# A change to a kernel

A Trainium2 kernel in raw Bass. Each change is traced through the code before it is run; then its result is given, and at the end why.

## The inputs

From the reference program:

~~~python
D_MODEL = 1024
BATCH = 1
SEQ = 1024
DEPTH = 1
HEAD_DIM = 64
N_Q_HEADS = D_MODEL // HEAD_DIM
N_KV_HEADS = 2
GQA_GROUP = N_Q_HEADS // N_KV_HEADS
WINDOW = 128
ATTN_WIDTH = N_Q_HEADS * HEAD_DIM
KV_WIDTH = N_KV_HEADS * HEAD_DIM
N_BUCKETS = 32
MAX_DISTANCE = 128
SGU_WIDTH = D_MODEL
SGU_GROUPS = 8
SGU_GROUP_DIM = SGU_WIDTH // SGU_GROUPS
CHUNK = 128
N_BRANCHES = 2
EPS = 1e-6
NEG_INF = -1e30
SPLITS = (ATTN_WIDTH, KV_WIDTH, KV_WIDTH, ATTN_WIDTH, SGU_WIDTH, SGU_WIDTH, SGU_WIDTH, D_MODEL, D_MODEL)
IN_COLS = 2 * ATTN_WIDTH + 2 * KV_WIDTH + 3 * SGU_WIDTH + N_BRANCHES * D_MODEL
kernel_name = "hybrid_swa_sink_gmlp_gated_block"
_drawn_inputs = setup_inputs
def setup_inputs(seed: int = 0) -> dict:
    key = jax.random.key(seed)
    ks = jax.random.split(key, 16)
    f32 = jnp.float32
    nrm = lambda k, shape, s: jax.random.normal(k, shape, f32) * s
    return {
        "x": nrm(ks[0], (BATCH, SEQ, D_MODEL), 1.0),
        "rel_bias": nrm(ks[1], (N_BUCKETS, N_Q_HEADS), 0.5),
        "pre_norm": 1.0 + nrm(ks[2], (DEPTH, D_MODEL), 0.05),
        "post_norm": 1.0 + nrm(ks[3], (DEPTH, D_MODEL), 0.05),
        "w_in": nrm(ks[4], (DEPTH, D_MODEL, IN_COLS), D_MODEL ** -0.5),
        "sinks": nrm(ks[5], (DEPTH, N_Q_HEADS), 0.5),
        "sgu_ln_g": 1.0 + nrm(ks[6], (DEPTH, SGU_WIDTH), 0.05),
        "sgu_ln_b": nrm(ks[7], (DEPTH, SGU_WIDTH), 0.02),
        "w_spatial": nrm(ks[8], (DEPTH, SGU_GROUPS, CHUNK, CHUNK), CHUNK ** -0.5),
        "b_spatial": 1.0 + nrm(ks[9], (DEPTH, SGU_GROUPS, CHUNK), 0.1),
        "w_branch_a": nrm(ks[10], (DEPTH, ATTN_WIDTH, D_MODEL), ATTN_WIDTH ** -0.5),
        "w_branch_b": nrm(ks[11], (DEPTH, SGU_WIDTH, D_MODEL), SGU_WIDTH ** -0.5),
        "w_out": nrm(ks[12], (DEPTH, D_MODEL, D_MODEL), D_MODEL ** -0.5),
    }
def setup_inputs(seed=0):
    import zlib
    import numpy as np
    out = dict(_drawn_inputs(seed))
    spreads = {}
    factors = {'sinks': 8.0, 'sgu_ln_g': 2.929, 'sgu_ln_b': 7.314}
    for name, (base, spread) in spreads.items():
        noise = np.random.default_rng([zlib.crc32(name.encode()), seed]).standard_normal(out[name].shape)
        drawn = base * np.exp(spread * noise) if base else spread * noise
        out[name] = __import__('jax').numpy.asarray(drawn.astype(out[name].dtype))
    for name, factor in factors.items():
        out[name] = (out[name] * factor).astype(out[name].dtype)
    return out
~~~

## The kernel

This version passes the check below. Parts that the changes do not touch are left out, as marked.

~~~python
import numpy as np
import concourse.bass as bass
from concourse import mybir
from contextlib import ExitStack
P = 128
D_MODEL = 1024
SEQ = 1024
HEAD_DIM = 64
N_HEADS = D_MODEL // HEAD_DIM
N_KV = 2
KT = D_MODEL // P
NT = SEQ // P
# ... lines 13 to 18 left out
PAIRS = N_HEADS // 2
PAIRS_PER_KV = PAIRS // N_KV
Q_COL = 0
K_COL = Q_COL + D_MODEL
V_COL = K_COL + N_KV * HEAD_DIM
GA_COL = V_COL + N_KV * HEAD_DIM
# ... lines 25 to 33 left out
N_YA = N_ATT + 3 * PAIRS
# ... lines 35 to 37 left out
def bucket_runs():
    dist = np.arange(WINDOW)
    exact = N_BUCKETS // 2
    large = exact + (np.log(np.maximum(dist, exact) / exact)
                     / np.log(MAX_DISTANCE / exact) * (N_BUCKETS - exact)).astype(np.int32)
    bucket = np.where(dist < exact, dist, np.minimum(large, N_BUCKETS - 1))
    return [(int(b), int(np.argmax(bucket == b)), int(np.sum(bucket <= b))) for b in np.unique(bucket)]
class Chain:
    def __init__(self, eng, sem):
        self.eng, self.sem, self.base, self.k = eng, sem, 0, 0
    def link(self, ins):
        self.k += 1
        ins.then_inc(self.sem, 1)
        self.eng.wait_ge(self.sem, self.base + self.k)
    def at(self, base):
        self.base, self.k = base, 0
def build(nc, x, rel_bias, pre_norm, post_norm, w_in, sinks, sgu_ln_g, sgu_ln_b,
# ... lines 55 to 69 left out
    with ExitStack() as ctx:
        def sb(name, shape, dt=f32, scope=ctx):
            return scope.enter_context(nc.sbuf_tensor(name, shape, dt))
        def sem(name):
            return ctx.enter_context(nc.semaphore(name))
        ht_hi = sb("ht_hi", [P, KT * SEQ], f32r)
        ht_lo = sb("ht_lo", [P, KT * SEQ], f32r)
        g_hi = sb("g_hi", [P, KT * SEQ], f32r)
        g_lo = sb("g_lo", [P, KT * SEQ], f32r)
        raw = [sb(f"raw{b}", [P, 1024]) for b in range(2)]
        w_hi = [sb(f"w_hi{b}", [P, 1024], f32r) for b in range(2)]
        w_lo = [sb(f"w_lo{b}", [P, 1024], f32r) for b in range(2)]
        buf_t = sb("buf_t", [P, SEQ])
        buf_a = sb("buf_a", [P, SEQ])
# ... lines 84 to 89 stand in the diff
        msq = sb("msq", [P, 2])
        rstd = sb("rstd", [P, 2])
        bn6 = sb("bn6", [P, 12])
        mean_var = sb("mean_var", [P, 2])
        var_eps = sb("var_eps", [P, 1])
        ln_rstd = sb("ln_rstd", [P, 1])
        sink_b = sb("sink_b", [P, N_HEADS])
        sink_p = sb("sink_p", [P, 2])
        row_max = sb("row_max", [P, 2 * NT])
# ... lines 99 to 103 left out
        inv_den = sb("inv_den", [P, 2 * NT])
# ... lines 105 to 110 left out
            lnb_b = sb("lnb_b", [P, D_MODEL], f32, s0)
            bs_b = sb("bs_b", [P, KT * P], f32, s0)
            mix_b = [sb(f"mix_b{b}", [P, KT * P], f32, s0) for b in range(2)]
            vn_hi = sb("vn_hi", [P, D_MODEL], f32r, s0)
            vn_lo = sb("vn_lo", [P, D_MODEL], f32r, s0)
            ws_st = sb("ws_st", [P, KT * 2 * P], f32r, s0)
        with ExitStack() as s1:
            k_hi = sb("k_hi", [P, N_KV * SEQ], f32r, s1)
# ... lines 119 to 128 stand in the diff
            wo_lo = sb("wo_lo", [P, KT * HALF], f32r, s2)
            x_r = [sb(f"x_r{b}", [P, D_MODEL], f32, s2) for b in range(2)]
# ... lines 131 to 137 stand in the diff
        acc_free = [sem(f"acc_free{b}") for b in range(2)]
        x_in = [sem(f"x_in{b}") for b in range(2)]
        pre_in, ln_in, bs_in, wsp_in = sem("pre_in"), sem("ln_in"), sem("bs_in"), sem("wsp_in")
        rel_in, sink_in, bias_out, skew_out = sem("rel_in"), sem("sink_in"), sem("bias_out"), sem("skew_out")
        bias_made = sem("bias_made")
        const_ok, wsp_ok = sem("const_ok"), sem("wsp_ok")
        ssq_ok, msq_ok, rstd_ok, h_ok = sem("ssq_ok"), sem("msq_ok"), sem("rstd_ok"), sem("h_ok")
        tr_done = sem("tr_done")
# ... lines 146 to 148 left out
        vb_lo_dve, vb_lo_pool = sem("vb_lo_dve"), sem("vb_lo_pool")
        wsh_ok, wsl_ok = sem("wsh_ok"), sem("wsl_ok")
        vg_ok, var_ok, lnr_ok, vn_ok = sem("vg_ok"), sem("var_ok"), sem("lnr_ok"), sem("vn_ok")
        vnh_ok, vnl_ok = sem("vnh_ok"), sem("vnl_ok")
        mix_done, mix_lo_out, mix_ok, mix_biased = sem("mix_done"), sem("mix_lo_out"), sem("mix_ok"), sem("mix_biased")
        mix_out = [sem(f"mix_out{b}") for b in range(2)]
        mix_in, gelu_ok, gate_t_ok, um_ok, prod_ok = sem("mix_in"), sem("gelu_ok"), sem("gate_t_ok"), sem("um_ok"), sem("prod_ok")
        ghi_ok, g_ready = sem("ghi_ok"), sem("g_ready")
# ... lines 157 to 167 stand in the diff
        sigr_in, accr_in, mrg_ok, mhi_ok = sem("sigr_in"), sem("accr_in"), sem("mrg_ok"), sem("mhi_ok")
        post_in, xr_in = sem("post_in"), [sem(f"xr_in{b}") for b in range(2)]
        mt_hi, mt_lo = sem("mt_hi"), sem("mt_lo")
        osq_ok, oms_ok, ors_ok, y_ok = sem("osq_ok"), sem("oms_ok"), sem("ors_ok"), sem("y_ok")
        y_out = [sem(f"y_out{b}") for b in range(2)]
        wo_in = [sem(f"wo_in{b}") for b in range(2)]
        wo_lo_dve, half_done, yw_ok, ssum_ok = sem("wo_lo_dve"), sem("half_done"), sem("yw_ok"), sem("ssum_ok")
        dve_own, pool_own, waited = sem("dve_own"), sem("pool_own"), sem("waited")
        block = ctx.enter_context(nc.Block())
        def stand_alone(eng):
            eng.sem_inc(waited, 1)
# ... lines 179 to 204 left out
        def _(sp):
            def load_raw(n, b, src, col):
                sp.wait_ge(hi_done, n - 1)
                stand_alone(sp)
                sp.wait_ge(lo_done, n - 1)
                stand_alone(sp)
# ... lines 211 to 218 left out
            def copy_h(t, b):
                sp.wait_ge(hs_lo, t + 1)
                stand_alone(sp)
# ... lines 222 to 240 left out
            def spill_mix(t, b):
                sp.wait_ge(mix_biased, t + 1)
                stand_alone(sp)
# ... lines 244 to 290 left out
            def load_pair(p, i, r, last):
# ... lines 292 to 295 left out
                    sp.dma_start(bias_t[:, :].rearrange("p (h j) -> p h j", h=2),
                                 bass.AP(skew_d, p * (2 * P * BIAS_ROW) + (P - 1),
                                         [[BIAS_ROW - 1, P], [P * BIAS_ROW, 2], [1, 2 * P]])).then_inc(bias_in, 16)
                    if not last:
                        load_raw(n + 3, 1 - r, w_in_t, Q_COL + (p + 1) * P)
            with sp.Fori(0, PAIRS // 2 - 1) as i:
                for r in range(2):
                    load_pair(2 * i + r, i, r, False)
            for r in range(2):
                load_pair(PAIRS - 2 + r, PAIRS // 2 - 1, r, r == 1)
# ... lines 306 to 331 left out
            def store_last():
                for hf in range(2):
                    sp.wait_ge(y_ok, NT + hf)
                    cols = slice(hf * HALF, (hf + 1) * HALF)
# ... lines 336 to 348 left out
        def _(pe):
# ... lines 350 to 358 left out
            def run(ops):
                last = None
                for o, l, r, a, z in ops:
                    last = nc.tensor.matmul(o, l, r, start=a, stop=z, skip_group_check=True)
# ... lines 363 to 369 left out
            def transpose_h(t, b):
                pe.wait_ge(h_ok, t + 1)
                for k in range(KT):
                    last = nc.tensor.transpose(ps_t[:, k * P:(k + 1) * P], x_b[b][:, k * P:(k + 1) * P], ident[:, :])
                last.then_inc(tr_done, 1)
            def mix(t):
# ... lines 376 to 378 left out
                for g in range(KT):
                    c = slice(g * P, (g + 1) * P)
                    o = (ps_m, ps_t)[g // 4][:, g % 4 * 2 * P:(g % 4 + 1) * 2 * P]
                    nc.tensor.matmul(o, vn_hi[:, c], ws_st[:, g * 2 * P:(g + 1) * 2 * P], start=True, stop=False,
                                     skip_group_check=True)
                    last = nc.tensor.matmul(o[:, 0:P], vn_lo[:, c], ws_st[:, g * 2 * P:g * 2 * P + P], start=False, stop=True,
                                            skip_group_check=True)
# ... lines 386 to 406 left out
            def warm_up(n):
                for _ in range(n):
                    nc.tensor.transpose(ps_m[:, 0:P], ident[:, :], ident[:, :])
# ... lines 410 to 421 left out
            for g in range(KT):
                c = slice(g * P, (g + 1) * P)
                last = nc.tensor.transpose(ps_m[:, c], buf_b[:, c], ident[:, :])
# ... lines 425 to 450 left out
            for t in range(NT):
                last = nc.tensor.transpose(ps_m[:, t * P:(t + 1) * P], buf_b[:, t * P:(t + 1) * P], ident[:, :])
            last.then_inc(vt_done, 1)
            run(ops[12:]).then_inc(unit_done, 1)
            def pair(kv, p, i, c, r, final=False):
                q_rows = half(c, i, 6) + 1
                def scores(blk):
                    s = 8 * p + blk
                    if blk == 0:
                        pe.wait_ge(acc_free[r], q_rows)
                    pe.wait_ge(scores_used, s + 1)
                    lo = P if blk == 0 else 0
                    kc = kv * SEQ + (blk - 1) * P
                    for h in range(2):
                        for kbuf, a in ((k_hi, True), (k_lo, False)):
                            last = nc.tensor.matmul(ps_s[:, h * 256 + lo:(h + 1) * 256], q_st[h][:, blk * P:(blk + 1) * P],
                                                    kbuf[:, kc + lo:kc + 256], start=a, stop=not a, skip_group_check=True)
                    last.then_inc(scores_ok, 1)
                def transpose_p(blk):
                    s = 8 * p + blk
                    pe.wait_ge(prob_ok, s + 1)
# ... lines 472 to 495 stand in the diff
                def start_ya(j):
                    start_unit(N_YA + j, half(N_YA), j)
                    if j == 0:
                        pe.wait_ge(g_ready, 2 * KT - 1)
                ops_a = products(1 - r, w_hi[1 - r], w_lo[1 - r], ht_hi, ht_lo)
                ops_m = products(r, w_hi[r], w_lo[r], ht_hi, ht_lo)
                beside = [(lambda: start_unit(n0 + 1, half(c + 1, i, 6), 1 - r), ops_a, True),
                          (lambda: start_unit(n0 + 2, half(c + 2, i, 6), r), ops_m, True)]
                if final:
                    ya = [products(j, w_hi[j], w_lo[j], g_hi, g_lo) for j in range(2)]
                    beside += [(lambda: start_ya(0), ya[0][:-6], False), (lambda: start_ya(1), ya[1][:28], False),
# ... lines 507 to 513 stand in the diff
                        start()
# ... lines 515 to 522 stand in the diff
                                scores(k)
                        last = run([op])
                        m += 1
                    if ends:
                        last.then_inc(unit_done, 1)
            pe.wait_ge(klo_ok, 1)
            with pe.Fori(0, PAIRS_PER_KV // 2) as i:
                for r in range(2):
                    pair(0, 2 * i + r, i, N_ATT + 3 * r, r)
            with pe.Fori(PAIRS_PER_KV // 2, PAIRS // 2 - 1) as i:
                for r in range(2):
                    pair(1, 2 * i + r, i, N_ATT + 3 * r, r)
            for r in range(2):
                pair(1, PAIRS - 2 + r, PAIRS // 2 - 1, N_ATT + 3 * r, r, final=(r == 1))
# ... lines 537 to 539 left out
            def out_half(t, b, hf, ks=range(KT), first=False):
                rh, rl = ((wo_hi, wo_lo) if hf == 0 else (g_hi[:, 0:KT * HALF], g_hi[:, KT * HALF:2 * KT * HALF]))
                for k in ks:
                    if first and k % 2 == 0:
                        wait_wo(pe, 4 * hf + k // 2)
                    for l, r, kind in ((w_hi[b], rh, 0), (w_hi[b], rl, 1), (w_lo[b], rh, 2)):
                        last = nc.tensor.matmul(acc[b][:, hf * HALF:(hf + 1) * HALF], l[:, k * P:(k + 1) * P],
                                                r[:, k * HALF:(k + 1) * HALF], start=(k == 0 and kind == 0),
                                                stop=(k == KT - 1 and kind == 2), skip_group_check=True)
# ... lines 549 to 554 left out
            out_half(0, 0, 0, range(KT - 1), first=True)
# ... lines 556 to 561 left out
            out_half(0, 0, 1, first=True).then_inc(unit_done, 1)
# ... lines 563 to 576 left out
        def _(act):
            def split_hi(n, hn, b, dst=None):
                act.wait_ge(raw_in[b], 16 * (hn + 1 - N_U // 2))
                act.wait_ge(unit_done, n - 1)
                nc.scalar.activation(w_hi[b][:, :] if dst is None else dst, raw[b][:, :], ACT.Copy).then_inc(hi_done, 1)
            def vb_hi(k):
                act.wait_ge(vb_in[k % 4], 16 * (k // 4 + 1))
                nc.scalar.activation(tile(g_hi, k), land[k % 4][:, :], ACT.Copy).then_inc(hi_done, 1)
# ... lines 585 to 587 left out
            def h_hi(t, n_tr, b):
                act.wait_ge(tr_done, n_tr)
                nc.scalar.activation(w_hi[b][:, :], ps_t[:, :], ACT.Copy).then_inc(hs_hi, 1)
# ... lines 591 to 593 left out
            def mix_copy(t, ht, b):
                act.wait_ge(mix_done, t + 1)
                act.wait_ge(mix_out[b], 16 * (ht + 1))
                for q, ps in enumerate((ps_m, ps_t)):
                    last = nc.scalar.activation(mix_b[b][:, q * HALF:(q + 1) * HALF].rearrange("p (g t) -> p g t", g=4),
                                                ps[:, :].rearrange("p (g x t) -> p g x t", g=4, x=2)[:, :, 1, :], ACT.Copy)
                last.then_inc(mix_lo_out, 1)
            def vn_split(t, b):
                act.wait_ge(vn_ok, t + 1)
                nc.scalar.activation(vn_hi[:, :], v_buf[b][:, :], ACT.Copy).then_inc(vnh_ok, 1)
# ... lines 604 to 617 left out
            nc.scalar.activation(ws4[:, :, 0, :], ps_m[:, :].rearrange("p (g t) -> p g t", g=KT), ACT.Copy).then_inc(wsh_ok, 1)
# ... lines 619 to 621 left out
            def step(t, ht, b, mixes=True):
# ... lines 623 to 631 left out
            step(1, 0, 1, mixes=False)
            step(2, 0, 0)
            with act.Fori(1, NT // 2 - 1) as i:
                for b in (1, 0):
                    step(2 * i + 2 - b, i, b)
# ... lines 637 to 648 left out
            with act.Fori(0, KT) as g:
# ... lines 650 to 655 left out
                nc.scalar.activation(buf_t[:, :], acc[1][:, :], ACT.Tanh, scale=0.5).then_inc(gate_t_ok, 1)
                split_hi(n + 3, half(N_U + 3, g, 2), 1)
                act.wait_ge(prod_ok, g + 1)
                nc.scalar.activation(tile(g_hi, g), buf_t[:, :], ACT.Copy).then_inc(ghi_ok, 1)
            act.wait_ge(g_ready, KT)
            with act.Fori(0, KT) as j:
# ... lines 662 to 664 left out
                nc.scalar.activation(buf_t[:, :], acc[0][:, :], ACT.Tanh, scale=0.5).then_inc(acc_free[0], 1)
# ... lines 666 to 671 left out
            nc.scalar.activation(buf_a[:, :], acc[0][:, :], ACT.Copy).then_inc(acc_free[0], 1)
            split_hi(N_ATT, half(N_ATT), 0)
            act.wait_ge(acc_free[0], half(N_KVU) + 1)
            for kv in range(N_KV):
                rows = slice(kv * HEAD_DIM, (kv + 1) * HEAD_DIM)
                for hf in range(2):
                    last = nc.scalar.activation(k_hi[hf * HEAD_DIM:(hf + 1) * HEAD_DIM, kv * SEQ:(kv + 1) * SEQ],
                                                buf_a[rows, :], ACT.Copy)
            last.then_inc(khi_ok, 1)
            act.wait_ge(unit_done, N_KVU + 2)
            nc.scalar.activation(buf_b[:, :], acc[1][:, :], ACT.Copy).then_inc(acc_free[1], 1)
            split_hi(N_ATT + 1, half(N_ATT + 1), 1)
            def q_split(p, n0, hn, r):
                act.wait_ge(unit_done, n0 + 1)
                nc.scalar.activation(q_st[0][0:64, :], acc[r][0:64, :], ACT.Copy).then_inc(q_hi_ok, 1)
                nc.scalar.activation(q_st[1][64:128, :], acc[r][64:128, :], ACT.Copy).then_inc(q_hi_ok, 1)
                split_hi(n0 + 2, hn, r)
            act.wait_ge(vt_done, 1)
            for kv in range(N_KV):
                last = nc.scalar.activation(
                    v_st[:, :].rearrange("p (v t x d) -> p v t x d", v=N_KV, t=NT, x=2)[:, kv, :, 0, :],
                    ps_m[:, :].rearrange("p (t v d) -> p t v d", t=NT, v=N_KV)[:, :, kv, :], ACT.Copy)
            last.then_inc(vhi_ok, 1)
# ... lines 695 to 703 stand in the diff
                            act.wait_ge(oadd_ok, gg - 1)
                        o = ps_m[:, (g % 2) * 512:(g % 2 + 1) * 512]
                        nc.scalar.activation(o_tmp[g % 2][0:64, :], o[64:128, 0:256], ACT.Copy)
                        nc.scalar.activation(o_tmp[g % 2][64:128, :], o[0:64, 256:512], ACT.Copy).then_inc(otmp_ok, 1)
                    if k == 3:
# ... lines 709 to 739 stand in the diff
                act.wait_ge(og_ok, p + 1)
                nc.scalar.activation(tile(g_hi, p), buf_b[:, :], ACT.Copy).then_inc(ghi_ok, 1)
                act.wait_ge(siga_ok, p + 1)
                act.dma_start(sig_d[bass.ds(p, 1), :, :].rearrange("a p s -> p (a s)"), buf_t[:, :]).then_inc(spill_out, 16)
            with act.Fori(0, PAIRS // 2 - 1) as i:
                for r in range(2):
                    pair(2 * i + r, i, N_ATT + 3 * r, r)
            for r in range(2):
                pair(PAIRS - 2 + r, PAIRS // 2 - 1, N_ATT + 3 * r, r, final=(r == 1))
# ... lines 749 to 751 left out
            def merged_hi(j):
                act.wait_ge(mrg_ok, j + 1)
                nc.scalar.activation(tile(ht_hi, j), buf_b[:, :], ACT.Copy).then_inc(mhi_ok, 1)
            act.wait_ge(spill_out, 16 * (1 + KT + PAIRS))
# ... lines 756 to 764 left out
            def split_out(s):
# ... lines 766 to 772 left out
                nc.scalar.activation(tile(wo_hi if s < 4 else g_hi, s % 4), wo_land(s)[:, :], ACT.Copy).then_inc(hi_done, 1)
            def tile_hi(t, b, k0=0, k1=KT):
                act.wait_ge(unit_done, N_OUT + t - 1)
                nc.scalar.activation(w_hi[b][:, k0 * P:k1 * P].rearrange("p (k s) -> p k s", k=k1 - k0),
                                     ht_hi[:, :].bitcast(f32).rearrange("p (k s) -> p k s", k=KT)[:, k0:k1, bass.ds(t * P, P)],
                                     ACT.Copy).then_inc(mt_hi, 1)
# ... lines 779 to 789 left out
            def square_out(t, b, cols=slice(0, D_MODEL), acc_to=None):
                nc.scalar.activation(junk[:, cols], acc[b][:, cols], ACT.Square,
                                     accum_out=ssq[:, b:b + 1] if acc_to is None else acc_to).then_inc(osq_ok, 1)
# ... lines 793 to 807 left out
            for hf in range(2):
# ... lines 809 to 813 left out
                square_out(NT - 1, 1, slice(hf * HALF, (hf + 1) * HALF), ssq_h[:, hf:hf + 1])
        @block.gpsimd
        def _(pool):
            def split_lo(n, b):
                pool.wait_ge(hi_done, n + 1)
                nc.gpsimd.tensor_tensor(w_lo[b][:, :], raw[b][:, :], w_hi[b][:, :].bitcast(f32), ALU.subtract).then_inc(lo_done, 1)
            def split_lo_to(n, src, dst, hi):
                pool.wait_ge(hi_done, n + 1)
                nc.gpsimd.tensor_tensor(dst, src[:, :], hi.bitcast(f32), ALU.subtract).then_inc(lo_done, 1)
# ... lines 823 to 831 left out
            def vn_low(t, b):
                pool.wait_ge(vnh_ok, t + 1)
                nc.gpsimd.tensor_tensor(vn_lo[:, :], v_buf[b][:, :], vn_hi[:, :].bitcast(f32), ALU.subtract).then_inc(vnl_ok, 1)
            nc.gpsimd.memset(neg_half[:, :], -0.5).then_inc(pool_own, 1)
            nc.gpsimd.memset(ident[:, :], 0.0).then_inc(pool_own, 1)
            pool.wait_ge(pool_own, 2)
            nc.gpsimd.affine_select(out=ident[:, :], in_=ident[:, :], compare_op=ALU.not_equal, fill=1.0, base=0,
                                    pattern=[[-1, P]], channel_multiplier=1).then_inc(const_ok, 1)
            rsqrt_h(0, 0)
            def vb_lo(k):
                pool.wait_ge(hi_done, k + 1)
                nc.gpsimd.tensor_tensor(tile(g_lo, k), land[k % 4][:, :], tile(g_hi, k).bitcast(f32), ALU.subtract).then_inc(vb_lo_pool, 1)
# ... lines 844 to 847 left out
            nc.gpsimd.affine_select(out=buf_b[:, :].rearrange("p (g s) -> p g s", g=KT),
                                    in_=buf_b[:, :].rearrange("p (g s) -> p g s", g=KT), compare_op=ALU.is_ge, fill=0.0,
                                    base=0, pattern=[[0, KT], [-1, P]], channel_multiplier=1).then_inc(wsp_ok, 1)
            pool.wait_ge(bs_in, 16)
            def step(t, b, mixes=True):
# ... lines 853 to 857 left out
            step(1, 1, mixes=False)
            step(2, 0)
            with pool.Fori(1, NT // 2 - 1) as i:
                for b in (1, 0):
                    step(2 * i + 2 - b, b)
            rsqrt_ln(NT - 2)
            split_lo(N_U, 0)
            vn_low(NT - 2, 0)
            mix_bias(NT - 3, 1)
            rsqrt_ln(NT - 1)
            split_lo(N_U + 1, 1)
            vn_low(NT - 1, 1)
            mix_bias(NT - 2, 0)
# ... lines 871 to 879 stand in the diff
                                               1.0 / HEAD_DIM ** -0.5, 1.0, ALU.mult, ALU.mult)
            last.then_inc(bias_made, 1)
            with pool.Fori(N_U // 2 + 1, N_ATT // 2 - 1) as h:
                for b in range(2):
                    split_lo(2 * h + 2 + b, b)
            split_lo(N_ATT, 0)
            split_lo(N_ATT + 1, 1)
# ... lines 887 to 904 stand in the diff
                        split_lo(n0 + 4, r)
                if not final:
                    pool.wait_ge(oadd_ok, 4 * p + 4)
                    nc.gpsimd.tensor_tensor(buf_b[:, :], buf_b[:, :], buf_a[:, :], ALU.mult).then_inc(og_ok, 1)
                    pool.wait_ge(ghi_ok, KT + p + 1)
                    nc.gpsimd.tensor_tensor(tile(g_lo, p), buf_b[:, :], tile(g_hi, p).bitcast(f32), ALU.subtract).then_inc(g_ready, 1)
                    split_lo(n0 + 5, 1 - r)
            with pool.Fori(0, PAIRS // 2 - 1) as i:
                for r in range(2):
                    pair(2 * i + r, i, N_ATT + 3 * r, r)
            for r in range(2):
                pair(PAIRS - 2 + r, PAIRS // 2 - 1, N_ATT + 3 * r, r, final=(r == 1))
# ... lines 917 to 936 left out
        def _(dve):
            own = Chain(dve, dve_own)
            def mean_sq(t, b):
                dve.wait_ge(ssq_ok, t + 1)
                nc.vector.tensor_scalar(msq[:, b:b + 1], ssq[:, b:b + 1], 1.0 / D_MODEL, EPS, ALU.mult, ALU.add).then_inc(msq_ok, 1)
            def norm_h(t, b):
                dve.wait_ge(rstd_ok, t + 1)
                nc.vector.scalar_tensor_tensor(out=x_b[b][:, :], in0=x_b[b][:, :], scalar=rstd[:, b:b + 1],
                                               in1=pre_b[:, :], op0=ALU.mult, op1=ALU.mult).then_inc(h_ok, 1)
            def h_lo(t, b):
                dve.wait_ge(hs_hi, t + 1)
                nc.vector.tensor_tensor(w_lo[b][:, :], ps_t[:, :], w_hi[b][:, :].bitcast(f32), ALU.subtract).then_inc(hs_lo, 1)
            def mix_read(t, b):
                dve.wait_ge(mix_lo_out, t + 1)
                for q, ps in enumerate((ps_m, ps_t)):
# ... lines 952 to 955 left out
            def ln_stats(ht, b):
# ... lines 957 to 959 left out
                own.link(last)
                stand_alone(dve)
                own.link(nc.vector.bn_aggr(mean_var[:, :], bn6[:, :].rearrange("p (a s) -> p a s", s=6)))
                nc.vector.tensor_scalar(var_eps[:, :], mean_var[:, 1:2], EPS, None, ALU.add).then_inc(var_ok, 1)
            def ln_apply(t, b):
                v = v_buf[b]
                dve.wait_ge(lnr_ok, t + 1)
                own.link(nc.vector.tensor_scalar(v[:, :], v[:, :], mean_var[:, 0:1], ln_rstd[:, 0:1],
                                                 ALU.subtract, ALU.mult))
                own.link(nc.vector.tensor_tensor(v[:, :], v[:, :], lng_b[:, :], ALU.mult))
                nc.vector.tensor_tensor(v[:, :], v[:, :], lnb_b[:, :], ALU.add).then_inc(vn_ok, 1)
            LN_LINKS = 4
            def vb_lo(k):
                dve.wait_ge(hi_done, k + 1)
                nc.vector.tensor_tensor(tile(g_lo, k), land[k % 4][:, :], tile(g_hi, k).bitcast(f32), ALU.subtract).then_inc(vb_lo_dve, 1)
            def step(t, ht, b, mixes=True):
# ... lines 976 to 997 left out
            nc.vector.tensor_tensor(ws4[:, :, 1, :], ps_m[:, :].rearrange("p (g t) -> p g t", g=KT),
                                    ws4f[:, :, 0, :], ALU.subtract).then_inc(wsl_ok, 1)
            dve.wait_ge(ln_in, 32)
            dve.wait_ge(bs_in, 16)
            step(1, 0, 1, mixes=False)
            step(2, 0, 0)
            with dve.Fori(1, NT // 2 - 1) as i:
                own.at(2 * LN_LINKS * i)
                for b in (1, 0):
                    step(2 * i + 2 - b, i, b)
            own.at(LN_LINKS * (NT - 2))
# ... lines 1009 to 1015 left out
            with dve.Fori(0, KT) as g:
                dve.wait_ge(acc_free[0], half(N_U + 2, g, 2))
                dve.wait_ge(mix_in, 16 * (g + 1))
                nc.vector.tensor_tensor(buf_a[:, :], buf_a[:, :], buf_b[:, :], ALU.mult).then_inc(um_ok, 1)
                dve.wait_ge(gate_t_ok, g + 1)
                nc.vector.scalar_tensor_tensor(out=buf_t[:, :], in0=buf_t[:, :], scalar=1.0, in1=acc[1][:, :],
                                               op0=ALU.add, op1=ALU.mult).then_inc(acc_free[1], 1)
                dve.wait_ge(um_ok, g + 1)
                dve.wait_ge(acc_free[1], half(N_U + 2, g, 2))
                nc.vector.scalar_tensor_tensor(out=buf_t[:, :], in0=buf_t[:, :], scalar=0.5, in1=buf_a[:, :],
                                               op0=ALU.mult, op1=ALU.mult).then_inc(prod_ok, 1)
                dve.wait_ge(prod_ok, g + 1)
                dve.wait_ge(ghi_ok, g + 1)
                nc.vector.tensor_tensor(tile(g_lo, g), buf_t[:, :], tile(g_hi, g).bitcast(f32), ALU.subtract).then_inc(g_ready, 1)
            base = own.base + own.k
            with dve.Fori(0, KT) as j:
                own.at(base + j)
                dve.wait_ge(acc_free[0], half(N_MB + 2, j, 2))
                own.link(nc.vector.tensor_scalar(buf_t[:, :], buf_t[:, :], 0.5, 0.5, ALU.mult, ALU.add))
                dve.wait_ge(unit_done, N_MB + 2 + 2 * j)
                dve.wait_ge(spill_out, 16 * (j + 1))
                nc.vector.tensor_tensor(buf_a[:, :], acc[1][:, :], buf_t[:, :], ALU.mult).then_inc(acc_free[1], 1)
            base = base + KT
            dve.wait_ge(khi_ok, 1)
            for kv in range(N_KV):
                rows = slice(kv * HEAD_DIM, (kv + 1) * HEAD_DIM)
                cols = slice(kv * SEQ, (kv + 1) * SEQ)
                for hf in range(2):
                    last = nc.vector.tensor_tensor(k_lo[hf * HEAD_DIM:(hf + 1) * HEAD_DIM, cols], buf_a[rows, :],
                                                   k_hi[rows, cols].bitcast(f32), ALU.subtract)
            last.then_inc(klo_ok, 1)
            dve.wait_ge(vhi_ok, 1)
            v5 = v_st[:, :].rearrange("p (v t x d) -> p v t x d", v=N_KV, t=NT, x=2)
            v5f = v_st[:, :].bitcast(f32).rearrange("p (v t x d) -> p v t x d", v=N_KV, t=NT, x=2)
            for kv in range(N_KV):
                last = nc.vector.tensor_tensor(
                    v5[:, kv, :, 1, :], ps_m[:, :].rearrange("p (t v d) -> p t v d", t=NT, v=N_KV)[:, :, kv, :],
                    v5f[:, kv, :, 0, :], ALU.subtract)
            last.then_inc(scores_used, 1)
            dve.wait_ge(sink_in, 16)
            def q_lo(p, r):
                dve.wait_ge(q_hi_ok, 2 * p + 1)
                nc.vector.tensor_tensor(q_st[0][64:128, :], acc[r][0:64, :], q_st[0][0:64, :].bitcast(f32), ALU.subtract)
                dve.wait_ge(q_hi_ok, 2 * p + 2)
# ... lines 1060 to 1071 stand in the diff
                        o = ps_m[:, (g % 2) * 512:(g % 2 + 1) * 512]
                        cols = slice(g * 256, (g + 1) * 256)
# ... lines 1074 to 1088 stand in the diff
                        dve.wait_ge(scores_used, 8 * p + k + 2)
                        nc.vector.tensor_scalar(neg_max[:, c2], row_max[:, c2], -1.0, None, ALU.mult)
                        nc.vector.tensor_tensor(sink_d[:, c2], sink_p[:, :], row_max[:, c2],
                                                ALU.subtract).then_inc(max_ok, 1)
                    if 1 <= k < 9:
                        m2 = slice(2 * k - 2, 2 * k)
# ... lines 1095 to 1108 stand in the diff
                        nc.vector.scalar_tensor_tensor(out=buf_a[:, :], in0=buf_t[:, :], scalar=1.0, in1=acc[1 - r][:, :],
                                                       op0=ALU.add, op1=ALU.mult).then_inc(acc_free[1 - r], 1)
                if final:
                    dve.wait_ge(oadd_ok, 4 * p + 4)
                    nc.vector.tensor_tensor(buf_b[:, :], buf_b[:, :], buf_a[:, :], ALU.mult).then_inc(og_ok, 1)
                    dve.wait_ge(ghi_ok, KT + p + 1)
                    nc.vector.tensor_tensor(tile(g_lo, p), buf_b[:, :], tile(g_hi, p).bitcast(f32), ALU.subtract).then_inc(g_ready, 1)
# ... lines 1116 to 1125 stand in the diff
                dve.wait_ge(unit_done, N_OUT + t - 1)
                nc.vector.tensor_copy(w_lo[b][:, k0 * P:k1 * P].rearrange("p (k s) -> p k s", k=k1 - k0),
                                      ht_lo[:, :].bitcast(f32).rearrange("p (k s) -> p k s", k=KT)[:, k0:k1, bass.ds(t * P, P)]
                                      ).then_inc(mt_lo, 1)
            def merge(j, i, b):
                    dve.wait_ge(unit_done, N_YA + 1 + b + 2 * i)
                    dve.wait_ge(sigr_in, 16 * (j + 1))
                    nc.vector.tensor_tensor(buf_b[:, :], acc[b][:, :], buf_t[:, :], ALU.mult).then_inc(acc_free[b], 1)
                    dve.wait_ge(acc_free[b], half(N_YA + 2, i, 2))
# ... lines 1135 to 1137 left out
                    nc.vector.tensor_tensor(tile(ht_lo, j), buf_b[:, :], tile(ht_hi, j).bitcast(f32), ALU.subtract).then_inc(g_ready, 1)
# ... lines 1139 to 1150 left out
            for s in (5, 7):
                dve.wait_ge(hi_done, N_OUT + s + 1)
                nc.vector.tensor_tensor(tile(g_hi, s), wo_land(s)[:, :], tile(g_hi, s - 4).bitcast(f32), ALU.subtract).then_inc(wo_lo_dve, 1)
            dve.wait_ge(post_in, 16)
            ys = (buf_a, buf_b)
            def weigh(b, cols=slice(0, D_MODEL)):
                return nc.vector.tensor_tensor(ys[b][:, cols], acc[b][:, cols], buf_t[:, cols], ALU.mult).then_inc(yw_ok, 1)
            def mean_sq_out(b):
                nc.vector.tensor_scalar(msq[:, b:b + 1], ssq[:, b:b + 1], 1.0 / D_MODEL, EPS, ALU.mult, ALU.add).then_inc(oms_ok, 1)
            def norm_out(b, cols=slice(0, D_MODEL)):
                nc.vector.scalar_tensor_tensor(out=ys[b][:, cols], in0=ys[b][:, cols], scalar=rstd[:, b:b + 1],
                                               in1=x_r[b][:, cols], op0=ALU.mult, op1=ALU.add).then_inc(y_ok, 1)
            def out_tile(t, b, ht, first):
                if not first:
# ... lines 1165 to 1167 left out
                nc.vector.tensor_tensor(ys[b][:, :], acc[b][:, :], buf_t[:, :], ALU.mult).then_inc(acc_free[b], 1)
# ... lines 1169 to 1183 left out
            weigh(1, slice(0, HALF))
# ... lines 1185 to 1188 left out
            weigh(1, slice(HALF, D_MODEL))
# ... lines 1190 to 1192 left out
            for hf in range(2):
                norm_out(1, slice(hf * HALF, (hf + 1) * HALF))
# ... lines 1195 to 1209 left out
~~~

## The check

Each version is built for the chip and then run in the instruction-level simulator with its race detector on. The run must end, and the outputs must be finite and agree with the reference within bounds. A version can fail by a data race, a semaphore race, a deadlock, NaN or inf, wrong values, a read of memory that it has not written, or a refusal by the build. The simulator fills memory that was never written with NaN and refuses most reads of bytes that still belong to an earlier tile.

## Change 1, to the kernel above

~~~diff
--- before.py
+++ after.py
@@ -84,6 +84,7 @@
         buf_b = sb("buf_b", [P, SEQ])
         junk = sb("junk", [P, SEQ], bf16)
         ident = sb("ident", [P, P])
+        before = sb("before", [P, 256])
         neg_half = sb("neg_half", [P, 1])
         ssq = sb("ssq", [P, 2])
         ssq_h = sb("ssq_h", [P, 2])
@@ -119,10 +120,11 @@
             k_lo = sb("k_lo", [P, N_KV * SEQ], f32r, s1)
             v_st = sb("v_st", [P, N_KV * NT * P], f32r, s1)
             q_st = [sb(f"q_st{h}", [P, SEQ], f32r, s1) for h in range(2)]
-            pt_hi = sb("pt_hi", [P, 512], f32r, s1)
-            pt_lo = sb("pt_lo", [P, 512], f32r, s1)
-            prob = [sb(f"prob{b}", [P, 512], f32, s1) for b in range(3)]
+            prob = [sb(f"prob{b}", [P, 256], f32, s1) for b in range(3)]
+            pt_packed = sb("pt_packed", [P, 512], f32r, s1)
+            pt = [sb(f"pt{b}", [P, 1024], f32r, s1) for b in range(2)]
             bias_t = sb("bias_t", [P, 512], f32, s1)
+            bias_p = sb("bias_p", [P, 256], f32, s1)
             o_tmp = [sb(f"o_tmp{b}", [P, 256], f32, s1) for b in range(2)]
         with ExitStack() as s2:
             wo_hi = sb("wo_hi", [P, KT * HALF], f32r, s2)
@@ -131,7 +133,7 @@
         acc = [ctx.enter_context(nc.psum_tensor(f"acc{b}", [P, 1024], f32)) for b in range(2)]
         ps_t = ctx.enter_context(nc.psum_tensor("ps_t", [P, 1024], f32))
         ps_m = ctx.enter_context(nc.psum_tensor("ps_m", [P, 1024], f32))
-        ps_s, ps_p = ps_t[:, 0:512], ps_t[:, 512:1024]
+        ps_s, ps_p = ps_t[:, 0:512], ps_t[:, 512:768]
         raw_in = [sem(f"raw_in{b}") for b in range(2)]
         hi_done, lo_done = sem("hi_done"), sem("lo_done")
         unit_done = sem("unit_done")
@@ -157,11 +159,12 @@
         mtan_ok, acc_ok, spill_out = sem("mtan_ok"), sem("acc_ok"), sem("spill_out")
         kraw_ok, khi_ok, klo_ok = sem("kraw_ok"), sem("khi_ok"), sem("klo_ok")
         vraw_ok, vt_done, vhi_ok, vlo_ok = sem("vraw_ok"), sem("vt_done"), sem("vhi_ok"), sem("vlo_ok")
-        bias_in = sem("bias_in")
+        bias_in, before_ok = sem("bias_in"), sem("before_ok")
         q_hi_ok, q_ok = sem("q_hi_ok"), sem("q_ok")
         scores_ok, scores_used, max_ok, exp_ok, inv_ok, prob_ok = (
             sem("scores_ok"), sem("scores_used"), sem("max_ok"), sem("exp_ok"), sem("inv_ok"), sem("prob_ok"))
-        pt_done, pth_ok, ptl_ok, pv_done = sem("pt_done"), sem("pth_ok"), sem("ptl_ok"), sem("pv_done")
+        pt_done, pth_ok, ptl_ok, pt_ok, pv_done = (
+            sem("pt_done"), sem("pth_ok"), sem("ptl_ok"), sem("pt_ok"), sem("pv_done"))
         otmp_ok, oadd_ok, gtan_ok, gate_ok, og_ok = (
             sem("otmp_ok"), sem("oadd_ok"), sem("gtan_ok"), sem("gate_ok"), sem("og_ok"))
         siga_ok = sem("siga_ok")
@@ -472,24 +475,24 @@
                     if blk > 0:
                         pe.wait_ge(ptl_ok, s)
                     for h in range(2):
-                        for kb in ((1,) if blk == 0 else (0, 1)):
-                            c0 = (2 * h + kb) * P
-                            last = nc.tensor.transpose(ps_p[:, c0:c0 + P], prob[blk % 3][:, c0:c0 + P], ident[:, :])
+                        c = slice(h * P, (h + 1) * P)
+                        last = nc.tensor.transpose(ps_p[:, c], prob[blk % 3][:, c], ident[:, :])
                     last.then_inc(pt_done, 1)
                 def values(blk):
-                    s = 8 * p + blk
-                    pe.wait_ge(ptl_ok, s + 1)
+                    pe.wait_ge(pt_ok, 8 * p + blk + 1)
                     if blk in (4, 6):
                         pe.wait_ge(oadd_ok, 4 * p + blk // 2 - 1)
-                    heads = lambda t, c0: t.rearrange("p (h c) -> p h c", h=2)[:, :, c0:c0 + P]
-                    o = heads(ps_m[:, (blk // 2 % 2) * 512:(blk // 2 % 2 + 1) * 512], (blk % 2) * P)
+                    o = ps_m[:, (blk // 2 % 2) * 512:(blk // 2 % 2 + 1) * 512].rearrange(
+                        "p (h c) -> p h c", h=2)[:, :, (blk % 2) * P:(blk % 2 + 1) * P]
                     kbs = (1,) if blk == 0 else (0, 1)
                     for kb in kbs:
                         v0 = (kv * NT + blk - 1 + kb) * P
-                        for pt in (pt_hi, pt_lo):
-                            last = nc.tensor.matmul(o, v_st[:, v0:v0 + P], heads(pt[:, :], kb * P),
-                                                    start=(kb == kbs[0] and pt is pt_hi),
-                                                    stop=(kb == 1 and pt is pt_lo), skip_group_check=True)
+                        for x in range(2):
+                            c0 = (2 * kb + x) * 256
+                            last = nc.tensor.matmul(o, v_st[:, v0:v0 + P],
+                                                    pt[blk % 2][:, c0:c0 + 256].rearrange("p (h c) -> p h c", h=2),
+                                                    start=(kb == kbs[0] and x == 0), stop=(kb == 1 and x == 1),
+                                                    skip_group_check=True)
                     if blk % 2:
                         last.then_inc(pv_done, 1)
                 n0 = c + 6 * i
@@ -507,7 +510,7 @@
                                (lambda: pe.wait_ge(g_ready, 2 * KT), ya[0][-6:], True), (None, ya[1][28:], True)]
                 else:
                     beside.append((lambda: start_unit(n0 + 3, half(c + 3, i, 6), 1 - r), ops_a, True))
-                at = [18 + 12 * k for k in range(11)]
+                at = [18 + 11 * k for k in range(12)]
                 m = 0
                 for start, ops, ends in beside:
                     if start:
@@ -515,8 +518,8 @@
                     for n, op in enumerate(ops):
                         if m in at:
                             k = at.index(m)
-                            if 3 <= k:
-                                values(k - 3)
+                            if 4 <= k:
+                                values(k - 4)
                             if 2 <= k < 10:
                                 transpose_p(k - 2)
                             if k < 8:
@@ -695,9 +698,9 @@
             q_split(0, N_ATT, half(N_ATT + 2), 0)
             def pair(p, i, c, r, final=False):
                 n0 = c + 6 * i
-                for k in range(12):
-                    if k >= 5 and k % 2:
-                        g = (k - 5) // 2
+                for k in range(13):
+                    if k >= 6 and k % 2 == 0:
+                        g = (k - 6) // 2
                         gg = 4 * p + g
                         act.wait_ge(pv_done, gg + 1)
                         if g >= 2:
@@ -709,31 +712,27 @@
                         act.wait_ge(unit_done, n0 + 2)
                         act.wait_ge(spill_out, 16 * (1 + KT) + 16 * p)
                         nc.scalar.activation(buf_t[:, :], acc[1 - r][:, :], ACT.Tanh, scale=0.5).then_inc(gtan_ok, 1)
-                    if k == 7:
+                    if k == 8:
                         act.wait_ge(unit_done, n0 + 3)
                         act.wait_ge(acc_free[1 - r], half(c + 1, i, 6) + 1)
                         nc.scalar.activation(buf_t[:, :], acc[r][:, :], ACT.Tanh, scale=0.5).then_inc(acc_free[r], 1)
                     if 2 <= k < 10:
                         s = 8 * p + k - 2
                         act.wait_ge(pt_done, s + 1)
-                        if k == 2:
-                            last = nc.scalar.activation(pt_hi[:, :].rearrange("p (h c) -> p h c", h=2)[:, :, P:256],
-                                                        ps_p.rearrange("p (h c) -> p h c", h=2)[:, :, P:256], ACT.Copy)
-                        else:
-                            last = nc.scalar.activation(pt_hi[:, :], ps_p, ACT.Copy)
-                        last.then_inc(pth_ok, 1)
+                        if k > 2:
+                            act.wait_ge(pt_ok, s)
+                        nc.scalar.activation(pt_packed[:, 0:256], ps_p, ACT.Copy).then_inc(pth_ok, 1)
                     if k < 8:
                         s = 8 * p + k
-                        lo = P if k == 0 else 0
                         act.wait_ge(max_ok, s + 1)
                         for h in range(2):
-                            w = prob[k % 3][:, h * 256 + lo:(h + 1) * 256]
+                            w = prob[k % 3][:, h * P:(h + 1) * P]
                             nc.scalar.activation(w, w, ACT.Exp, bias=neg_max[:, 2 * k + h:2 * k + h + 1],
                                                  accum_out=row_sum[:, 2 * k + h:2 * k + h + 1])
                         nc.scalar.activation(sink_e[:, 2 * k:2 * k + 2], sink_d[:, 2 * k:2 * k + 2], ACT.Exp).then_inc(exp_ok, 1)
                     if k == 3:
                         split_hi(n0 + 3, half(c + 3, i, 6), 1 - r)
-                    if k == 7:
+                    if k == 8:
                         split_hi(n0 + 4, half(c + 4, i, 6), r)
                 if not final:
                     q_split(p + 1, n0 + 3, half(c + 5, i, 6), 1 - r)
@@ -871,9 +870,14 @@
             mix_bias(NT - 1, 1)
             for b in range(2):
                 split_lo(N_U + 2 + b, b)
+            nc.gpsimd.memset(before[:, :], 1.0).then_inc(pool_own, 1)
+            pool.wait_ge(pool_own, 3)
+            nc.gpsimd.affine_select(out=before[:, :].rearrange("p (h j) -> p h j", h=2),
+                                    in_=before[:, :].rearrange("p (h j) -> p h j", h=2), compare_op=ALU.is_ge, fill=0.0,
+                                    base=-1, pattern=[[0, 2], [1, P]], channel_multiplier=-1).then_inc(before_ok, 1)
             pool.wait_ge(rel_in, 16)
             nc.gpsimd.memset(bias_row[:, :], NEG_INF / HEAD_DIM ** -0.5).then_inc(pool_own, 1)
-            pool.wait_ge(pool_own, 3)
+            pool.wait_ge(pool_own, 4)
             for bucket, d0, d1 in bucket_runs():
                 last = nc.gpsimd.tensor_scalar(bias_row[:, 2 * P - d1:2 * P - d0],
                                                rel_t[:, bucket:bucket + 1].to_broadcast([N_HEADS, d1 - d0]),
@@ -887,18 +891,29 @@
             split_lo(N_ATT + 2, 0)
             def pair(p, i, c, r, final=False):
                 n0 = c + 6 * i
-                for k in range(8):
-                    s = 8 * p + k
-                    lo = P if k == 0 else 0
-                    pool.wait_ge(inv_ok, s + 1)
-                    stand_alone(pool)
-                    for h in range(2):
-                        w = prob[k % 3][:, h * 256 + lo:(h + 1) * 256]
-                        last = nc.gpsimd.tensor_scalar(w, w, inv_den[:, 2 * k + h:2 * k + h + 1], 0.5, ALU.mult, ALU.mult)
-                    last.then_inc(prob_ok, 1)
-                    if k == 3:
+                for k in range(10):
+                    if 1 <= k < 9:
+                        pool.wait_ge(inv_ok, 8 * p + k)
+                        stand_alone(pool)
+                        for h in range(2):
+                            w = prob[(k - 1) % 3][:, h * P:(h + 1) * P]
+                            last = nc.gpsimd.tensor_scalar(w, w, inv_den[:, 2 * k - 2 + h:2 * k - 1 + h], 0.5, ALU.mult, ALU.mult)
+                        last.then_inc(prob_ok, 1)
+                    if k >= 2:
+                        blk = k - 2
+                        pool.wait_ge(ptl_ok, 8 * p + blk + 1)
+                        stand_alone(pool)
+                        for kb, first, step in ((0, -1, -1), (1, 0, 1)):
+                            if kb == 0 and blk == 0:
+                                continue
+                            last = nc.gpsimd.affine_select(
+                                out=pt[blk % 2][:, kb * 512:(kb + 1) * 512].rearrange("p (y q) -> p y q", y=4),
+                                in_=pt_packed[:, :].rearrange("p (y q) -> p y q", y=4), compare_op=ALU.is_ge, fill=0.0,
+                                base=first, pattern=[[0, 4], [step, P]], channel_multiplier=-step)
+                        last.then_inc(pt_ok, 1)
+                    if k == 4:
                         split_lo(n0 + 3, 1 - r)
-                    if k == 7:
+                    if k == 9:
                         pool.wait_ge(acc_free[r], half(c + 2, i, 6) + 1)
                         stand_alone(pool)
                         nc.gpsimd.tensor_scalar(buf_t[:, :], buf_t[:, :], 0.5, 0.5, ALU.mult, ALU.add).then_inc(siga_ok, 1)
@@ -1060,12 +1075,21 @@
                 nc.vector.tensor_tensor(q_st[1][0:64, :], acc[r][64:128, :], q_st[1][64:128, :].bitcast(f32),
                                         ALU.subtract).then_inc(acc_free[r], 1)
             q_lo(0, 0)
+            dve.wait_ge(before_ok, 1)
+            before_i = before[:, :].bitcast(mybir.dt.int32)
+            heads = lambda t: t.rearrange("p (h j) -> p h j", h=2)
+            blocks = lambda t: t.rearrange("p (h b j) -> p h b j", h=2, b=2)
+            PAIR_LINKS = 3 + (NT - 1) + NT
             def pair(p, i, c, r, final=False):
                 own.link(nc.vector.tensor_copy(sink_p[:, :], sink_b[:, bass.ds(2 * p, 2)]))
                 dve.wait_ge(bias_in, 16 * (p + 1))
-                for k in range(12):
-                    if k >= 5 and k % 2:
-                        g = (k - 5) // 2
+                stand_alone(dve)
+                own.link(nc.vector.tensor_copy(heads(bias_p[:, :]), blocks(bias_t[:, :])[:, :, 1, :]))
+                stand_alone(dve)
+                own.link(nc.vector.copy_predicated(heads(bias_p[:, :]), heads(before_i), blocks(bias_t[:, :])[:, :, 0, :]))
+                for k in range(13):
+                    if k >= 6 and k % 2 == 0:
+                        g = (k - 6) // 2
                         if g == 0:
                             dve.wait_ge(g_ready, KT + p)
                         dve.wait_ge(otmp_ok, 4 * p + g + 1)
@@ -1074,15 +1098,22 @@
                         nc.vector.tensor_tensor(buf_b[0:64, cols], o[0:64, 0:256], o_tmp[g % 2][0:64, :], ALU.add)
                         nc.vector.tensor_tensor(buf_b[64:128, cols], o[64:128, 256:512], o_tmp[g % 2][64:128, :],
                                                 ALU.add).then_inc(oadd_ok, 1)
+                    if 2 <= k < 10:
+                        dve.wait_ge(pth_ok, 8 * p + k - 1)
+                        nc.vector.tensor_tensor(pt_packed[:, 256:512], ps_p, pt_packed[:, 0:256].bitcast(f32),
+                                                ALU.subtract).then_inc(ptl_ok, 1)
                     if k < 8:
-                        lo = P if k == 0 else 0
                         c2 = slice(2 * k, 2 * k + 2)
                         dve.wait_ge(scores_ok, 8 * p + k + 1)
                         stand_alone(dve)
+                        if k > 0:
+                            own.link(nc.vector.copy_predicated(blocks(ps_s)[:, :, 1, :], heads(before_i), blocks(ps_s)[:, :, 0, :]))
+                            stand_alone(dve)
                         for h in range(2):
-                            cs = slice(h * 256 + lo, (h + 1) * 256)
+                            cs = slice(h * P, (h + 1) * P)
+                            bias = bias_p[:, cs] if k else bias_t[:, h * 256 + P:(h + 1) * 256]
                             last = nc.vector.tensor_tensor_reduce(
-                                out=prob[k % 3][:, cs], in0=ps_s[:, cs], in1=bias_t[:, cs], scale=HEAD_DIM ** -0.5,
+                                out=prob[k % 3][:, cs], in0=ps_s[:, h * 256 + P:(h + 1) * 256], in1=bias, scale=HEAD_DIM ** -0.5,
                                 scalar=sink_p[:, h:h + 1], op0=ALU.add, op1=ALU.max,
                                 accum_out=row_max[:, 2 * k + h:2 * k + h + 1])
                         last.then_inc(scores_used, 1)
@@ -1095,14 +1126,6 @@
                         dve.wait_ge(exp_ok, 8 * p + k)
                         own.link(nc.vector.tensor_tensor(denom[:, m2], row_sum[:, m2], sink_e[:, m2], ALU.add))
                         nc.vector.reciprocal(inv_den[:, m2], denom[:, m2]).then_inc(inv_ok, 1)
-                    if 2 <= k < 10:
-                        dve.wait_ge(pth_ok, 8 * p + k - 1)
-                        if k == 2:
-                            v = lambda t: t.rearrange("p (h c) -> p h c", h=2)[:, :, P:256]
-                            last = nc.vector.tensor_tensor(v(pt_lo[:, :]), v(ps_p), v(pt_hi[:, :].bitcast(f32)), ALU.subtract)
-                        else:
-                            last = nc.vector.tensor_tensor(pt_lo[:, :], ps_p, pt_hi[:, :].bitcast(f32), ALU.subtract)
-                        last.then_inc(ptl_ok, 1)
                     if k == 3:
                         dve.wait_ge(g_ready, KT + p)
                         dve.wait_ge(gtan_ok, p + 1)
@@ -1116,10 +1139,10 @@
                 else:
                     q_lo(p + 1, 1 - r)
             with dve.Fori(0, PAIRS // 2 - 1) as i:
-                own.at(base + 2 * (NT + 1) * i)
+                own.at(base + 2 * PAIR_LINKS * i)
                 for r in range(2):
                     pair(2 * i + r, i, N_ATT + 3 * r, r)
-            own.at(base + 2 * (NT + 1) * (PAIRS // 2 - 1))
+            own.at(base + 2 * PAIR_LINKS * (PAIRS // 2 - 1))
             for r in range(2):
                 pair(PAIRS - 2 + r, PAIRS // 2 - 1, N_ATT + 3 * r, r, final=(r == 1))
             def tile_lo(t, b, k0=0, k1=KT):
~~~

### Trace

**Step 1: hunks.**
- Allocations: `before` [P,256] added. In s1, `pt_hi`/`pt_lo` go, `prob` shrinks to 256 columns, and `pt_packed`, `pt[2]`, `bias_p` arrive.
- PSUM and semaphores: `ps_p` shrinks to `ps_t[:, 512:768]`. `before_ok` and `pt_ok` are added.
- PE: one transpose per head. `values` reads `pt[blk % 2]` after `pt_ok`, at `values(k - 4)`. Op spacing is 18+11k, 12 entries.
- ACT: 13 steps, output groups at k=6,8,10,12, copies into `pt_packed`, the second tanh and split at k=8.
- Pool: builds `before`, `pool_own` waits become 3 and 4, loop of 10, masked expansion into `pt`.
- DVE: `bias_p`, predicated copies, `ptl` moved before the scores, `PAIR_LINKS`.

**Step 2: is packing the right mathematics?** `before` keeps 1.0 where -1 + j - p >= 0, so j > p. With a window of 128, a key j of the previous block lies at distance 128+p-j, below 128 exactly when j > p. A current-block key needs j <= p. Each packed column thus holds exactly one visible key. Block 0 takes current keys with `bias_t[:, h * 256 + P:(h + 1) * 256]`, so future keys still get the bias row's fill. The bits of 1.0 as int32 are nonzero, and those of 0.0 are zero.

**Step 3: does the expansion put keys back correctly?** After the transpose the partition is the key and the column is (h, q). `pt_packed` holds hi in 0:256 and lo in 256:512, so y = (x, h). For kb=0 the test is -1 - q + p >= 0, key > query. For kb=1 it is q - p >= 0. The output at kb*512 + x*256 equals `c0 = (2 * kb + x) * 256`. Block 0 neither writes nor reads kb=0, so nothing unwritten is read. `o` is [P,2,128], matching the [P,2,128] moving operand inside one bank.

**Step 4: are the predicated copies legal?** The mask is in SBUF and the data is the sole PSUM tensor input of `copy_predicated(blocks(ps_s)[:, :, 1, :], heads(before_i), blocks(ps_s)[:, :, 0, :])`. The Trainium skill's PSUM page allows VectorE one PSUM tensor input and 4-byte writes; both hold. For k > 0 `scores` writes all 512 columns, since `lo` is 0. In `bias_p` all inputs start at partition 0. Pool touches only SBUF tensors.

**Step 5: link count.** Per pair: `sink_p`, the `bias_p` copy and its predicated copy give 3; k=1..7 gives 7; the denominators at k=1..8 give 8. That is 18, and `PAIR_LINKS = 3 + 7 + 8` = 18. Trip i starts at base+36i, and the tail at base+108. Any later `own` use is left out, but the running k stays right. `pool_own`: two increments earlier, `before` third, `bias_row` fourth; the waits 3 and 4 match.

**Step 6: can `pt_packed` be overwritten early?** At k=5 ACT waits `pt_ok` 8p+3, so Pool has expanded blocks 0 to 2 before block 3's copy. DVE's low half follows `pth_ok`, so it inherits that. At k=2 the wait is skipped. For p > 0, ACT at k=12 of the prior pair waited `pv_done` 4p (in the new p), whose `values(7)` had waited `pt_ok` 8p. Closed by that chain.

**Step 7: can Pool overwrite `pt[blk % 2]` while PE reads it?** Pool has no direct wait on `values(blk-2)`. PE step blk+2 issues `values(blk-2)` and then `transpose_p(blk)`. Pool waits `ptl_ok` for blk, which needs `pth_ok`, which needs `pt_done` from that later transpose. The TensorE page states that matmuls complete in program order, and a transpose is one. For a middle case, blk=4 writes `pt[0]` after transpose 4, issued after `values(2)`. Block 0 of the next pair follows `values(6)` likewise.

**Step 8: three `prob` buffers and `ps_p`.** At step k DVE writes `prob[k % 3]` after waiting `pth_ok` 8p+k-1, so transposes through block k-2 are complete, covering k-3. At k=0,1 of the next pair, the prior k=9 wait covers blocks 6 and 7. `ps_p` is rewritten only after `ptl_ok` s; block 0's case is covered by the prior `values(7)`. `ps_s` and `ps_p` lie in different banks.

**Step 9: does the moved subtraction deadlock?** DVE step k now needs transpose k-2 before scores k; PE issues them in that order. Transpose k-2 needs `prob_ok` 8p+k-1, hence Pool trip k-1, hence DVE's reciprocal at k-1 and `ptl` of block k-3 at most: all earlier steps. ACT's copy at k needs `pt_ok` for k-3, from Pool trip k-1. First trip: at m=18 only `scores(0)` runs. Middle: step 7 at m=95 is before the second unit's last op ends, and ACT's `unit_done` n0+3 wait stands at k=8, after everything PE step 7 needs. Last: m=139 is below 144 ops, so `values(7)` is issued.

**Step 10: unit starts and the output groups.** The third unit at m=96 needs `split_lo(n0 + 3)`, Pool trip 4, which needs only step 4. In the final pair `start_ya(1)` at m=138 precedes `values(7)`. It needs `split_lo(n0 + 4)` from Pool trip 9, which needs block 7's `ptl` from PE step 9 at m=117. No cycle appears. `values(4)` at step 8 waits for group 0, added by DVE at k=6 from `values(1)` at step 5. `values(6)` at step 10 waits for group 1, from k=8 and `values(3)` at step 7.

**Step 11: `bias_p` and `bias_t` reuse.** The k=7 reads of `bias_p` finish before the `scores_used` wait in the same pair. `bias_t` is last read at k=0, earlier than before. The DMA's own wait is left out.

**Step 12: space.** Removed: 4096 + 3072 = 7168 bytes per partition. Added: 2048 + 8192 + 1024 + 1024 = 12288. Growth is 5120. Printed large tensors with s1: 131072 + 24576 + 12288 + 2048 + 512 + 1024 = 171520, plus s1 51200, gives 222720. The printed small tensors add well under 1 KiB; other unseen ones may add a few. Active size is 229376, leaving about 6 KiB before those. The version before already needed 217600, above 208 KiB, so the scratch reserve does not bind this kernel. The s0 total cannot be formed; it grows by only 1024. In s2, `x_r` now overlaps `prob`, `pt_packed` and `pt[0]`; its load wait is left out, but the old `pt_lo` beneath `x_r[0]` was read until `values(7)`, which follows every new use there.

**Step 13: weighing.** No printed line yields a fault. The riskiest access is Pool's write of `pt[blk % 2]` without a direct PE wait, closed by `pool.wait_ge(ptl_ok, 8 * p + blk + 1)` through `pt_done`. Residual risk sits in the unseen space total and scope overlaps. The forecast is a pass.

Verdict before the run: it passes the check (chance of passing: 80 in 100).

### Result

The version passed the check.

## Why change 1 passed

A near version deadlocked:

~~~text
DeadlockException: Deadlock detected!
simulate(): machine quiescent with 11 timeline(s) still parked — deadlock:
  Core 0: ACT waits for PL, PL waits for DVE, DVE waits for ACT.
  The program has branches, so an instruction said to be still to come may never run.
  Core 0: ACT is stuck at I-4035 (Activation, kernel.py:724): pt_ok (Sem179) is 0 and must be >= 1. PL I-4814 (TensorScalarAffineSelect, kernel.py:909) would add 1, but comes 4 instructions after I-4809, where PL is stuck; 31 more instructions would add to it.
[cut]
~~~

From that version to this one:

~~~diff
--- before.py
+++ after.py
@@ -893,10 +893,10 @@
                 n0 = c + 6 * i
                 for k in range(10):
-                    if k < 8:
-                        pool.wait_ge(inv_ok, 8 * p + k + 1)
+                    if 1 <= k < 9:
+                        pool.wait_ge(inv_ok, 8 * p + k)
                         stand_alone(pool)
                         for h in range(2):
-                            w = prob[k % 3][:, h * P:(h + 1) * P]
-                            last = nc.gpsimd.tensor_scalar(w, w, inv_den[:, 2 * k + h:2 * k + h + 1], 0.5, ALU.mult, ALU.mult)
+                            w = prob[(k - 1) % 3][:, h * P:(h + 1) * P]
+                            last = nc.gpsimd.tensor_scalar(w, w, inv_den[:, 2 * k - 2 + h:2 * k - 1 + h], 0.5, ALU.mult, ALU.mult)
                         last.then_inc(prob_ok, 1)
                     if k >= 2:
~~~

The weak point is how Pool's two jobs share one queue: scaling `prob` and expanding `pt_packed`. The rule, from the code, is that a wait ahead of `pt_ok` must not depend on work that itself waits for that `pt_ok`.

ACT at k=3 waits `pt_ok` 1 before its block 1 copy. Pool adds that in trip 2.

In the near version trip 2 first waited `pool.wait_ge(inv_ok, 8 * p + k + 1)`, which is 3. DVE raises `inv_ok` to 3 at step 3, but earlier in that step it runs `dve.wait_ge(pth_ok, 8 * p + k - 1)`, which is 2. That increment comes from the ACT copy that is stuck. The message shows the same ring: ACT waits for Pool, Pool for DVE, DVE for ACT, with `pt_ok` at 0 and 1 needed. The part printed does not name the waits of Pool and DVE, but it puts Pool 4 instructions before the select that adds to `pt_ok`, which fits the `inv_ok` wait ahead of the two scalings; DVE's wait follows from the code.

The passing version scales one block later: `pool.wait_ge(inv_ok, 8 * p + k)` asks trip 2 for only 2. DVE gives that at step 2, after `pth_ok` 1, whose ACT copy at k=2 has no `pt_ok` wait. In general, ACT's copy at step k needs Pool trip k-1, which needs DVE step k-1.

The trace in hindsight. The forecast was right. Step 9 decided it: "ACT's copy at k needs pt_ok for k-3, from Pool trip k-1" and its link back to DVE's reciprocal at k-1 are the true chain, though it does not quote the shifted `inv_ok` wait, and step 13 ranks Pool's write of `pt[blk % 2]` as riskier. The recounts agree: 18 links, 222720 bytes, and m = 95, 117 and 139.

Step 11 left the `bias_t` load wait unseen, and step 12 left unseen the wait before the `x_r` load, the small tensors and the s0 total. The pass settles for the checker that the tensors fit and that no race was reported there; it settles nothing for a chip.

To carry over. When one in-order queue gets two jobs per loop trip, as Pool does here, check for each trip that the first job's wait does not depend, through the other engines, on the second job's increment in that same trip.
